# A change to a kernel

A Trainium2 kernel in Tile for eight cores. Each change is traced through the code before it is run; then its result is given, and at the end why.

## The inputs

From the reference program:

~~~python
D_MODEL = 2048
BATCH = 1
SEQ = 256
DEPTH = 1
CONV_CH = D_MODEL // 2
CONV_K = 31
HEAD_DIM = 128
HEADS_PER_GROUP = 4
DILATED_GROUPS = ((128, 1), (512, 4), (2048, 16))
N_GROUPS = len(DILATED_GROUPS)
N_ATTN_HEADS = HEADS_PER_GROUP * N_GROUPS
ATTN_WIDTH = N_ATTN_HEADS * HEAD_DIM
ATTN_OUT_WIDTH = HEADS_PER_GROUP * HEAD_DIM
BAND_BLOCK = 128
OFF_Q = 2 * CONV_CH
OFF_K = OFF_Q + ATTN_WIDTH
OFF_V = OFF_K + ATTN_WIDTH
OFF_G = OFF_V + ATTN_WIDTH
IN_COLS = OFF_G + 2 * D_MODEL
PEER_HEADS = 8
PEER_NKEYS = 128
PEER_EXPERTS = PEER_NKEYS * PEER_NKEYS
PEER_TOPK = 16
PEER_QDIM = 256
PEER_HALF = PEER_QDIM // 2
PEER_CHUNK = 128
EPS = 1e-6
kernel_name = "hybrid_conv_dilatedattn_peer_adaln"
_drawn_inputs = setup_float32
def setup_float32(seed: int = 0) -> dict:
    key = jax.random.key(0)
    ks = jax.random.split(key, 24)
    D, L = D_MODEL, DEPTH
    nrm = lambda k, shape, s: jax.random.normal(k, shape, jnp.float32) * s
    return {
        "x": nrm(ks[0], (BATCH, SEQ, D), 1.0),
        "c": nrm(ks[1], (BATCH, D), 1.0),
        "norm1_g": 1.0 + nrm(ks[2], (L, D), 0.02),
        "norm2_g": 1.0 + nrm(ks[3], (L, D), 0.02),
        "w_ada": nrm(ks[4], (L, D, 6 * D), 0.5 * D ** -0.5),
        "b_ada": nrm(ks[5], (L, 6 * D), 0.01),
        "w_in": nrm(ks[6], (L, D, IN_COLS), D ** -0.5),
        "conv_dw": nrm(ks[7], (L, CONV_K, CONV_CH), CONV_K ** -0.5),
        "conv_db": nrm(ks[8], (L, CONV_CH), 0.01),
        "conv_ln_g": 1.0 + nrm(ks[9], (L, CONV_CH), 0.02),
        "conv_ln_b": nrm(ks[10], (L, CONV_CH), 0.01),
        "w_conv_out": nrm(ks[11], (L, CONV_CH, D), CONV_CH ** -0.5),
        "b_conv_out": nrm(ks[12], (L, D), 0.01),
        "q_norm_g": 1.0 + nrm(ks[13], (L, N_ATTN_HEADS, HEAD_DIM), 0.02),
        "k_norm_g": 1.0 + nrm(ks[14], (L, N_ATTN_HEADS, HEAD_DIM), 0.02),
        "w_attn_o": nrm(ks[15], (L, ATTN_OUT_WIDTH, D), ATTN_OUT_WIDTH ** -0.5),
        "w_out": nrm(ks[16], (L, D, D), D ** -0.5),
        "peer_w_q": nrm(ks[17], (L, D, PEER_HEADS * PEER_QDIM), D ** -0.5),
        "peer_sub_keys": nrm(ks[18], (L, PEER_HEADS, 2, PEER_NKEYS, PEER_HALF), PEER_HALF ** -0.5),
        "peer_w_up": nrm(ks[19], (L, PEER_EXPERTS, D), D ** -0.5),
        "peer_w_down": nrm(ks[20], (L, PEER_EXPERTS, D), PEER_HEADS ** -0.5),
    }
def setup_float32(seed=0):
    import zlib
    import numpy as np
    out = dict(_drawn_inputs(seed))
    spreads = {}
    factors = {'norm1_g': 8.0,
     'norm2_g': 22.509,
     'b_ada': 6.273,
     'conv_db': 35.296,
     'conv_ln_g': 25.219,
     'conv_ln_b': 52.955,
     'b_conv_out': 37.258,
     'q_norm_g': 8.0,
     'k_norm_g': 8.0}
    for name, (base, spread) in spreads.items():
        noise = np.random.default_rng([zlib.crc32(name.encode()), seed]).standard_normal(out[name].shape)
        drawn = base * np.exp(spread * noise) if base else spread * noise
        out[name] = __import__('jax').numpy.asarray(drawn.astype(out[name].dtype))
    for name, factor in factors.items():
        out[name] = (out[name] * factor).astype(out[name].dtype)
    return out
def setup_inputs():
    return {k: jnp.asarray(v).astype(jnp.bfloat16) for k, v in setup_float32(0).items()}
~~~

## The kernel

This version passes the check below. Parts that the changes do not touch are left out, as marked.

~~~python
import contextlib
import concourse.bass as bass
from concourse import mybir
from concourse.masks import make_identity
G8 = [list(range(8))]
E8 = ("core_a", "core_b", "hbm")
F32 = mybir.dt.float32
F16 = mybir.dt.float16
BF = mybir.dt.bfloat16
I32 = mybir.dt.int32
U32 = mybir.dt.uint32
A = mybir.ActivationFunctionType
O = mybir.AluOpType
AX = mybir.AxisListType
EPS = 1e-6
DEPTH = 4
OFF_Q, OFF_K, OFF_V, OFF_G = 2048, 3584, 5120, 6656
def input_shard_spec():
    return {
        "norm2_g": (None, E8),
        "conv_dw": (None, None, E8),
        "conv_db": (None, E8),
# ... lines 23 to 32 left out
    }
def exchange(tc, items):
    with tc.collective(replica_groups=G8, shared_outs=[it[0] for it in items], sems=len(items)) as cc:
        incs = []
        for sem, (o, i, kind, pat) in zip(cc.sems, items):
            incs.append(cc.remote_dma_broadcast_einops(o, i, remote_sem=sem, **{kind: pat}))
        return [cc.wait_inc(sem, inc, acquire=[it[0]]) for sem, inc, it in zip(cc.sems, incs, items)]
def kernel(tc, ins, outs):
    nc = tc.nc
    ET = mybir.EngineType
    with tc.manual_schedule(engines={ET.PE, ET.DVE, ET.Activation}):
        _body(tc, ins, outs)
def _body(tc, ins, outs):
    nc = tc.nc
    V, S, P, T = nc.vector, nc.scalar, nc.gpsimd, nc.tensor
    flight, holds = [], []
    def behind(i, other, why):
        tc.add_manual_dep(i.ins, other.ins.name, mybir.DependencyInfo(mybir.DependencyClass.Sync, mybir.DependencyReason.DATA), reason=why)
    depth = [DEPTH]
    def load(out, in_):
        i = nc.sync.dma_start(out=out, in_=in_)
        if len(flight) >= depth[0]:
            behind(i, flight[-depth[0]], "load depth")
        while holds:
            behind(i, holds.pop(), "exchange first")
        flight.append(i)
    def rsqrt(o, x_, tmp, n):
        V.tensor_single_scalar(tmp[:, 0:n].bitcast(I32), x_.bitcast(I32), 1, op=O.arith_shift_right)
        V.tensor_scalar(o.bitcast(I32), tmp[:, 0:n].bitcast(I32), -1.0, 1597463007.0, op0=O.mult, op1=O.add)
        for _ in range(2):
            V.tensor_tensor(tmp[:, 0:n], o, o, op=O.mult)
            V.scalar_tensor_tensor(tmp[:, 0:n], tmp[:, 0:n], -0.5, x_, op0=O.mult, op1=O.mult)
            V.scalar_tensor_tensor(o, tmp[:, 0:n], 1.5, o, op0=O.add, op1=O.mult)
# ... lines 66 to 70 left out
    with contextlib.ExitStack() as es:
        cst = es.enter_context(tc.sbuf_pool(name="cst", bufs=1))
        big = es.enter_context(tc.sbuf_pool(name="big", bufs=1))
        upp = es.enter_context(tc.sbuf_pool(name="upp", bufs=1))
        act = es.enter_context(tc.sbuf_pool(name="act", bufs=1))
        sm = es.enter_context(tc.sbuf_pool(name="sm", bufs=1))
        ps = es.enter_context(tc.psum_pool(name="ps", bufs=1))
        K = 1024
        def pa(name, bufs=4):
            return ps.tile([128, 512], F32, name=name, tag="a", bufs=bufs)
        def ptr(name, dt=F16):
            return ps.tile([128, 1024], dt, name=name, tag="t", bufs=2)
        def pss(name, shape=(128, 512), dt=F32):
            return ps.tile(list(shape), dt, name=name, tag="s", bufs=2)
        cT = cst.tile([128, 16], BF, name="cT")
        nc.sync.dma_start(out=cT[:], in_=ins["c"][0].rearrange("(p j) -> p j", p=128))
        xv = ins["x"][0].rearrange("(a p) d -> p a d", p=128)
        x = act.tile([128, 2, 2048], BF, name="x", offset=0)
        wada = ins["w_ada"][0].rearrange("(p j) n -> p j n", p=128)
        ada = [upp.tile([128, 16, 256], BF, name=f"ada{c}", offset=c * 8 * K) for c in range(6)]
        def load_ada(c):
            for h in range(4):
                load(ada[c][:, h * 4:h * 4 + 4], wada[:, h * 4:h * 4 + 4, bass.ds(pid * 256 + c * 2048, 256)])
        for a_ in range(2):
# ... lines 95 to 97 left out
        vecA = cst.tile([16, 128], BF, name="vecA")
        sdma(out=vecA[:], in_=ins["norm1_g"][0].rearrange("(j p) -> j p", p=128))
        bad = cst.tile([6, 256], BF, name="bad")
# ... lines 101 to 103 left out
        win = ins["w_in"][0].rearrange("(k p) n -> p k n", p=128)
        def load_w(dst, col, w=256, step=4):
            for h in range(0, 16, step):
                load(dst[:, h:h + step], win[:, h:h + step, bass.ds(col, w)])
        wg = big.tile([128, 2, 16, 128], BF, name="wg", offset=0)
        wqk = big.tile([128, 16, 512], BF, name="wqk", offset=8 * K)
        wv = big.tile([128, 16, 256], BF, name="wv", offset=24 * K)
        wgt = big.tile([128, 2, 16, 256], BF, name="wgt", offset=32 * K)
# ... lines 112 to 114 left out
        vec = cst.tile([42, 128], BF, name="vec")
# ... lines 116 to 123 left out
        skey = sm.tile([128, 2, 128], BF, name="skey")
# ... lines 125 to 130 left out
        wao = big.tile([128, 4, 256], BF, name="wao", offset=60 * K)
        load(wao[:], ins["w_attn_o"][0].rearrange("(r p) n -> p r n", p=128))
        wco = big.tile([128, 8, 256], BF, name="wco", offset=56 * K)
        for h in range(2):
            load(wco[:, h * 4:h * 4 + 4], ins["w_conv_out"][0].rearrange("(r p) n -> p r n", p=128)[:, h * 4:h * 4 + 4])
        xo = sm.tile([128, 2, 256], BF, name="xo")
# ... lines 137 to 140 left out
        wo = big.tile([128, 16, 256], BF, name="wo", offset=48 * K)
        for h in range(4):
            load(wo[:, h * 4:h * 4 + 4], ins["w_out"][0].rearrange("(k p) n -> p k n", p=128)[:, h * 4:h * 4 + 4])
        wq = sm.tile([128, 16, 256], BF, name="wq")
        for h in range(4):
            load(wq[:, h * 4:h * 4 + 4], ins["peer_w_q"][0].rearrange("(p k) n -> p k n", p=128)[:, h * 4:h * 4 + 4])
        id32 = cst.tile([128, 128], F32, name="id32")
        make_identity(nc, id32[:])
        iota = cst.tile([128, 128], F16, name="iota")
        P.iota(iota[:], pattern=[[1, 128]], base=0, channel_multiplier=0, allow_small_or_imprecise_dtypes=True)
        dist = act.tile([128, 512], I32, name="dist", offset=24 * K)
        P.iota(dist[:].rearrange("p (a b) -> p a b", a=2), pattern=[[128, 2], [-1, 256]], base=0, channel_multiplier=1)
        id16 = cst.tile([128, 128], F16, name="id16")
        V.tensor_copy(id16[:], id32[:])
        idb = cst.tile([128, 128], BF, name="idb")
        V.tensor_copy(idb[:], id32[:])
        ones = cst.tile([128, 128], F32, name="ones")
        V.memset(ones[:], 1.0)
        wrm = cst.tile([128, 512], BF, name="wrm")
        V.memset(wrm[:], 0.5)
        def warm(n):
            pw = pa("pw")
            for _ in range(n):
                T.matmul(pw[:], idb[:], wrm[:], start=True, stop=True)
        u = sm.tile([128, 286], F16, name="u")
        V.memset(u[:, 0:30], 0.0)
        th = sm.tile([128, 16], F32, name="th")
        S.activation(th[:], cT[:], A.Tanh, scale=0.5)
        sc_ = sm.tile([128, 16], F32, name="sc_")
        V.scalar_tensor_tensor(sc_[:], th[:], 1.0, cT[:], op0=O.add, op1=O.mult)
        sil = cst.tile([128, 16, 2], F16, name="sil")
        V.tensor_scalar(sil[:, :, 0], sc_[:], 0.5, None, op0=O.mult)
        V.scalar_tensor_tensor(sil[:, :, 1], sc_[:], 0.5, sil[:, :, 0], op0=O.mult, op1=O.subtract)
        xss = sm.tile([128, 2, 2], F32, name="xss")
        xn = act.tile([128, 2, 2048], F16, name="xn", offset=8 * K)
        xsc = act.tile([128, 2, 1024], F32, name="xsc", offset=16 * K)
        for a_ in range(2):
# ... lines 178 to 180 left out
        xr = sm.tile([128, 2], F32, name="xr")
        xs1 = sm.tile([128, 2], F32, name="xs1")
        rtmp = sm.tile([128, 8], F32, name="rtmp")
# ... lines 184 to 186 left out
        for a_ in range(2):
# ... lines 188 to 190 left out
        for ct in range(2):
            T.transpose(vpa[:, 64 + 6 * ct:70 + 6 * ct], bad[:, ct * 128:(ct + 1) * 128], idb[0:6, 0:6])
        vTA = cst.tile([128, 28], F32, name="vTA")
# ... lines 194 to 197 left out
        mod = cst.tile([128, 6, 2], F32, name="mod")
        def gemv(chs, name):
            n = len(chs)
            gp = pss(name)
            for i, c in enumerate(chs):
                for j in range(16):
                    for ct in range(2):
                        T.matmul(gp[:, (i * 2 + ct) * 2:(i * 2 + ct) * 2 + 2], ada[c][:, j, ct * 128:(ct + 1) * 128],
                                 sil[:, j, :], start=(i == 0 and j == 0 and ct == 0), stop=(j == 15), skip_group_check=True)
            gv = gp[:, 0:4 * n].rearrange("p (c t) -> p c t", t=2)
            c0 = chs[0]
            mv = mod[:, c0:c0 + n, :].rearrange("p a b -> p (a b)")
            V.tensor_copy(mv, gv[:, :, 0])
            V.tensor_tensor(mv, mv, gv[:, :, 1], op=O.add)
            V.tensor_tensor(mod[:, c0:c0 + n, :], mod[:, c0:c0 + n, :], bada[:, c0:c0 + n, :], op=O.add)
        gemv([0, 1], "gp1")
        xT = []
        for q in range(4):
            pt = ps.tile([128, 4, 256], F16, name=f"xT{q}", tag="a", bufs=4)
# ... lines 217 to 220 left out
        m1r = sm.tile([128, 8, 4], F32, name="m1r")
        exchange(tc, [(m1r[:], mod[:, 0:2, :].rearrange("p a b -> p (a b)"), "repeat", "R p f -> S p R f")])
        a1 = sm.tile([128, 16], F32, name="a1")
# ... lines 224 to 226 left out
        hT = act.tile([128, 16, 256], F16, name="hT", offset=16 * K)
# ... lines 228 to 234 left out
        vT = cst.tile([128, 42], F32, name="vT")
        qkg = cst.tile([128, 2], F32, name="qkg")
        lnh = cst.tile([128, 2], F32, name="lnh")
        skT = cst.tile([128, 2, 128], BF, name="skT")
        dg = upp.tile([128, 31, 128], BF, name="dg", offset=48 * K)
        def columns():
            vps = ptr("vps", BF)
            T.transpose(vps[:, 0:42], vec[:], idb[0:42, 0:42])
            V.tensor_copy(vT[:], vps[:, 0:42])
            V.scalar_tensor_tensor(qkg[:], vT[:, 38:40], 128.0 ** -0.5, vT[:, 40:42], op0=O.mult, op1=O.mult)
            V.tensor_scalar(lnh[:], vT[:, 32:34], 0.5, None, op0=O.mult)
            for k in range(31):
                P.tensor_scalar(dg[:, k, :], idb[:], vT[:, k:k + 1], 0.5, op0=O.mult, op1=O.mult)
        msk = act.tile([128, 3, 512], F32, name="msk", offset=26 * K)
        dtmp = act.tile([128, 512], I32, name="dtmp", offset=32 * K)
# ... lines 250 to 255 left out
        bias = upp.tile([128, 2, 256], F32, name="bias", offset=62 * K)
        V.tensor_scalar(bias[:].rearrange("p a b -> p (a b)"), msk[:, bass.ds(grp, 1), :].rearrange("p a b -> p (a b)"),
                        1e30, -1e30, op0=O.mult, op1=O.add)
        qss = sm.tile([128, 2, 4], F32, name="qss")
        qn = upp.tile([128, 2, 512], F16, name="qn", offset=56 * K)
        vv = sm.tile([128, 2, 256], F16, name="vv")
        sq_ = sm.tile([128, 2, 128], F32, name="sq_")
        qr = sm.tile([128, 2, 4], F32, name="qr")
        pqk = []
        for a_ in range(2):
            pqk.append(pa(f"pqk{a_}"))
        for a_ in range(2):
# ... lines 268 to 274 left out
        for a_ in range(2):
# ... lines 276 to 278 left out
        for a_ in range(2):
# ... lines 280 to 291 left out
        pg = pa("pg")
        def glu(i):
            for k in range(16):
                T.matmul(pg[:, i * 256:(i + 1) * 256], wg[:, i, k, :], hT[:, k, :], start=(k == 0), stop=(k == 15))
        glu(0)
        glu(1)
        tg = sm.tile([128, 256], F32, name="tg")
        S.activation(tg[:], pg[:, 256:512], A.Tanh, scale=0.5)
        qkT = act.tile([128, 4, 256], F16, name="qkT", offset=32 * K)
        ptq = [ptr("ptq0"), ptr("ptq1")]
        for a_ in range(2):
# ... lines 303 to 308 left out
        md = sm.tile([128, 8], F32, name="md")
        mdv = md[:].rearrange("p (a j t) -> p a j t", a=2, j=2)
        nm = sm.tile([128, 4], F32, name="nm")
        sb_ = act.tile([128, 4, 256], F32, name="sb_", offset=28 * K)
        pr = upp.tile([128, 4, 256], F16, name="pr", offset=58 * K)
        prT = upp.tile([128, 4, 256], F16, name="prT", offset=60 * K)
        def score(ix):
            a_, j = ix // 2, ix % 2
            p_ = pss(f"psc{ix}")
            T.matmul(p_[:, 0:256], qkT[:, j, a_ * 128:(a_ + 1) * 128], qkT[:, 2 + j, :], start=True, stop=True)
            V.tensor_tensor(sb_[:, ix, :], p_[:, 0:256], bias[:, a_, :], op=O.add)
            V.reduce_max(mdv[:, a_, j, 0:1], sb_[:, ix, :], axis=AX.X)
            V.tensor_scalar(nm[:, ix:ix + 1], mdv[:, a_, j, 0:1], -1.0, None, op0=O.mult)
            S.activation(pr[:, ix, :], sb_[:, ix, :], A.Exp, bias=nm[:, ix:ix + 1], accum_out=mdv[:, a_, j, 1:2])
        def probT(ix):
            a_ = ix // 2
            pt = ptr(f"ptp{ix}")
            for kk in range(a_ + 1):
                T.transpose(pt[:, kk * 128:(kk + 1) * 128], pr[:, ix, kk * 128:(kk + 1) * 128], id16[:])
            S.copy(prT[:, ix, 0:(a_ + 1) * 128], pt[:, 0:(a_ + 1) * 128])
        def attnv(ix):
            a_, j = ix // 2, ix % 2
            for kk in range(a_ + 1):
                T.matmul(po[:, ix * 128:(ix + 1) * 128], prT[:, ix, kk * 128:(kk + 1) * 128], vv[:, kk, j * 128:(j + 1) * 128],
                         start=(kk == 0), stop=(kk == a_))
        tgt = act.tile([128, 4, 256], F32, name="tgt", offset=24 * K)
        pgt = [pa("pgt0"), None]
        def gate(i, ct):
            for k in range(16):
                T.matmul(pgt[i][:, ct * 256:(ct + 1) * 256], wgt[:, i, k, ct * 128:(ct + 1) * 128], hT[:, k, :],
                         start=(k == 0), stop=(k == 15))
        pc = pa("pc")
        def conv(k0, k1):
            for k in range(k0, k1):
                T.matmul(pc[:, 0:256], dg[:, k, :], u[:, k:k + 256], start=(k == 0), stop=(k == 30))
# ... lines 344 to 348 left out
        mdr = sm.tile([128, 8, 8], F32, name="mdr")
        exchange(tc, [(mdr[:], md[:], "repeat", "R p f -> S p R f")])
        conv(16, 31)
        cv = big.tile([128, 2, 256], F32, name="cv", offset=0)
# ... lines 353 to 358 left out
        cst_s = big.tile([1, 512], F32, name="cst_s", offset=2 * K)
        V.tensor_copy(cst_s[:], pst[:])
        str_ = big.tile([8, 512], F32, name="str_", offset=4 * K)
# ... lines 362 to 369 left out
        M = sm.tile([128, 2, 4], F32, name="M")
        V.tensor_tensor(M[:], m6[:, 0, :, :, 0], m6[:, 1, :, :, 0], op=O.max)
        V.tensor_tensor(M[:], M[:], m6[:, 2, :, :, 0], op=O.max)
        ex = sm.tile([128, 3, 2, 4], F32, name="ex")
# ... lines 374 to 376 left out
        zs = sm.tile([128, 3, 2, 4], F32, name="zs")
        for g in range(3):
            V.tensor_tensor(zs[:, g], ex[:, g], m6[:, g, :, :, 1], op=O.mult)
        zz = sm.tile([128, 2, 4], F32, name="zz")
# ... lines 381 to 383 left out
        fo = sm.tile([128, 4], F32, name="fo")
        V.tensor_tensor(fo[:], ex[:].rearrange("p g b c -> p (g b) c")[:, bass.ds(unit, 1), :].rearrange("p a c -> p (a c)"),
                        zz[:, bass.ds(par, 1), :].rearrange("p a c -> p (a c)"), op=O.mult)
        of = sm.tile([128, 4, 128], F16, name="of")
# ... lines 388 to 390 left out
        for a_ in range(2):
# ... lines 392 to 394 left out
        st = sm.tile([128, 2, 2], F32, name="st")
        V.tensor_scalar(st[:].rearrange("p a b -> p (a b)"), pls[:, 0:4], 1.0 / 1024, None, op0=O.mult)
        m2 = sm.tile([128, 2], F32, name="m2")
# ... lines 398 to 400 left out
        lnr = sm.tile([128, 4], F32, name="lnr")
# ... lines 402 to 407 left out
        oT = sm.tile([128, 512], F16, name="oT")
        S.copy(oT[:], pot[:, 0:512])
        orr = act.tile([128, 8, 512], F16, name="orr", offset=8 * K)
# ... lines 411 to 415 left out
        ln1 = big.tile([128, 256], F32, name="ln1", offset=6 * K)
# ... lines 417 to 419 left out
        ln2 = big.tile([128, 256], F32, name="ln2", offset=7 * K)
        S.activation(ln2[:], ln1[:], A.Tanh)
        uf = sm.tile([128, 256], F16, name="uf")
        V.scalar_tensor_tensor(uf[:], ln2[:], 1.0, ln1[:], op0=O.add, op1=O.mult)
        ur = act.tile([128, 8, 256], F16, name="ur", offset=0)
# ... lines 425 to 430 left out
        mg = sm.tile([128, 2, 256], F16, name="mg")
        yc = act.tile([128, 512], F32, name="yc", offset=4 * K)
        ya = act.tile([128, 512], F32, name="ya", offset=6 * K)
        pya = pa("pya")
        for ct in range(2):
            for r in range(6):
                for j in range(2):
                    T.matmul(pya[:, ct * 256:(ct + 1) * 256], wao[:, (r % 2) * 2 + j, ct * 128:(ct + 1) * 128],
                             orr[:, r, j * 256:(j + 1) * 256], start=(r == 0 and j == 0), stop=(r == 5 and j == 1))
        for ct in range(2):
            V.tensor_scalar(yc[:, ct * 256:(ct + 1) * 256], tgt[:, ct, :], 1.0, vT[:, 36 + ct:37 + ct], op0=O.add, op1=O.mult)
        V.scalar_tensor_tensor(ya[:], tgt[:, 2:4, :].rearrange("p a b -> p (a b)"), 1.0, pya[:], op0=O.add, op1=O.mult)
        V.tensor_tensor(ya[:], ya[:], yc[:], op=O.add)
        pyc = pa("pyc")
        for ct in range(2):
# ... lines 446 to 450 left out
        mr = act.tile([128, 2, 8, 256], F16, name="mr", offset=16 * K)
        arrived = exchange(tc, [(mr[:, ct], mg[:, ct, :], "repeat", "R p f -> S p R f") for ct in range(2)])
        raw = []
        def load_up(q):
            off = (8, 16, 24, 32, 40, 0, 56, 48)[q] * K
            if q in PEQ:
                t = big.tile([128, 2, 2048], BF, name=f"upr{q}", offset=off)
                raw.append(t)
                for i in range(2):
                    for h in range(2):
                        e = q * 2 + i
                        load(t[:, i, h * 1024:(h + 1) * 1024], ins["peer_w_up"][0, e * 128:(e + 1) * 128, h * 1024:(h + 1) * 1024])
                return
            t = big.tile([128, 8, 512], BF, name=f"upr{q}", offset=off)
            raw.append(t)
            for b in range(4):
                load(t[b * 32:(b + 1) * 32], ins["peer_w_up"][0, q * 256:(q + 1) * 256, b * 512:(b + 1) * 512].rearrange("(g e) f -> e g f", g=8))
        upT = []
        PEQ = (3,)
        def up_turn():
            e = len(upT)
            if e // 2 in PEQ:
                t = upp.tile([128, 16, 128], BF, name=f"upT{e}", offset=e * 4 * K)
                for h in range(2):
                    pt = ptr(f"ptu{e}_{h}", BF)
                    for k in range(8):
                        T.transpose(pt[:, k * 128:(k + 1) * 128], raw[e // 2][:, e % 2, h * 8 + k:2048:16], idb[:])
                    S.copy(t[:, h * 8:h * 8 + 8, :].rearrange("p a b -> p (a b)"), pt[:])
                upT.append([t[:, k, :] for k in range(16)])
                return
            t = upp.tile([128, 8, 4, 32], I32, name=f"upT{e}", offset=e * 4 * K)
            src = raw[e // 2][:, (e % 2) * 4:(e % 2) * 4 + 4, :].rearrange("p g f -> p (g f)").bitcast(I32)
            V.transpose(t[:].rearrange("p c g e -> p g c e"), src.rearrange("p (g i c) -> p g c i", g=4, i=32))
            v = t[:].rearrange("p c g e -> p (c g e)").bitcast(BF).rearrange("p (c n s) -> p c s n", c=8, s=2)
            upT.append([v[:, k // 2, k % 2, :] for k in range(16)])
# ... lines 486 to 490 left out
        modr = sm.tile([128, 2, 256], F32, name="modr")
        v2 = sm.tile([128, 2, 2], F32, name="v2")
        V.scalar_tensor_tensor(v2[:, 1], mod[:, 4, :], 1.0, vT[:, 34:36], op0=O.add, op1=O.mult)
        V.tensor_scalar(v2[:, 0], mod[:, 2, :], 0.5, None, op0=O.mult)
        vh = sm.tile([128, 2, 2, 2], F16, name="vh")
# ... lines 496 to 508 left out
        for ct in range(2):
            T.matmul(psh[0:1, ct * 128:(ct + 1) * 128], mod[:, 3, ct:ct + 1], id32[:], start=True, stop=True)
        shr = sm.tile([1, 256], F32, name="shr")
        S.copy(shr[:], psh[0:1, 0:256])
        ptm = pa("ptm")
        x1 = sm.tile([128, 2, 256], F32, name="x1")
        xq = act.tile([128, 2, 256], F32, name="xq", offset=10 * K)
        xa = sm.tile([128, 2, 256], F16, name="xa")
        ss = sm.tile([128, 2], F32, name="ss")
        x1q = act.tile([128, 2, 256], F32, name="x1q", offset=6 * K)
        ga2 = act.tile([128, 256], F32, name="ga2", offset=12 * K)
        xoa = act.tile([128, 2, 256], F32, name="xoa", offset=13 * K)
        V.tensor_tensor(ga2[:], modr[:, 0, :], modr[:, 1, :], op=O.mult)
        V.tensor_tensor(xoa[:], xo[:], modr[:, 1, :].unsqueeze(1).to_broadcast([128, 2, 256]), op=O.mult)
        for a_ in range(2):
# ... lines 524 to 533 left out
        sh16 = sm.tile([16, 16], F16, name="sh16")
        S.copy(sh16[:], psh[0:16, 256:272])
        xaT = act.tile([16, 16, 256], F16, name="xaT", offset=8 * K)
        pxt = [ps.tile([128, 4, 256], F16, name=f"pxt{q}", tag="ta"[q // 2], bufs=(2, 4)[q // 2]) for q in range(4)]
        for a_ in range(2):
            for k in range(16):
                T.transpose(pxt[k // 4][0:16, k % 4, a_ * 128:(a_ + 1) * 128], xa[:, a_, k:256:16], id16[:])
        for q in range(4):
            if q % 2 == 0:
                V.tensor_copy(xaT[:, q * 4:q * 4 + 4, :], pxt[q][0:16])
            else:
                S.copy(xaT[:, q * 4:q * 4 + 4, :], pxt[q][0:16])
        ssr = sm.tile([128, 8, 2], F32, name="ssr")
        sh2r = sm.tile([128, 16], F16, name="sh2r")
        xr2 = act.tile([128, 16, 256], F16, name="xr2", offset=0)
        arrived = exchange(tc, [(ssr[:], ss[:], "repeat", "R p f -> S p R f"),
                      (sh2r[:], sh16[:], "repeat", "R p f -> S (R p) f")]
                 + [(xr2[:, h * 8:h * 8 + 8].rearrange("p k t -> p (k t)"), xaT[:, h * 8:h * 8 + 8].rearrange("p k t -> p (k t)"),
                     "repeat", "R p f -> S (R p) f") for h in range(2)])
        warm(12)
        st2 = sm.tile([128, 2], F32, name="st2")
        V.reduce_sum(st2[:], ssr[:].rearrange("p r a -> p a r"), axis=AX.X)
        r2 = sm.tile([128, 2], F32, name="r2")
        V.tensor_scalar(st2[:], st2[:], 1.0 / 2048, EPS, op0=O.mult, op1=O.add)
        rsqrt(r2[:], st2[:], rtmp, 2)
        up_turn()
        up_turn()
        pnb = pss("pnb")
        for a_ in range(2):
            T.matmul(pnb[:, a_ * 128:(a_ + 1) * 128], r2[:, a_:a_ + 1].to_broadcast([128, 128]), id32[:], start=True, stop=True)
        warm(6)
        rs = sm.tile([128, 256], F16, name="rs")
        V.tensor_copy(rs[:], pnb[:, 0:256])
        h2 = act.tile([128, 16, 258], F16, name="h2", offset=24 * K)
        V.tensor_copy(h2[:, :, 256], sh2r[:])
        for q in range(4):
            V.tensor_tensor(h2[:, q * 4:q * 4 + 4, 0:256], xr2[:, q * 4:q * 4 + 4, :], rs[:].unsqueeze(1).to_broadcast([128, 4, 256]), op=O.mult)
        holds.append(arrived[-1])
        for q in range(4, 8):
            load_up(q)
            if q == 4:
                load_ada(5)
        for _ in range(2):
            up_turn()
        qT = sm.tile([128, 2, 256], F16, name="qT")
        qb = sm.tile([128, 2], F32, name="qb")
# ... lines 580 to 585 left out
        sc = act.tile([128, 4, 128], F32, name="sc", offset=12 * K)
        psc = pa("pscore")
        for a_ in range(2):
# ... lines 589 to 592 left out
        ga = act.tile([128, 16, 256], F16, name="ga", offset=16 * K)
        ub = sm.tile([128, 16], F32, name="ub")
        def up(e):
            p_ = pa(f"pu{e}")
            for k in range(16):
                T.matmul(p_[:, 0:257], upT[e][k], h2[:, k, 0:257], start=(k == 0), stop=(k == 15))
            S.copy(ub[:, e:e + 1], p_[:, 256:257])
            S.activation(ga[:, e, :], p_[:, 0:256], A.Gelu, bias=ub[:, e:e + 1])
        sct = sm.tile([128, 2, 128], F32, name="sct")
        tv = sm.tile([128, 4, 16], F32, name="tv")
        ti = sm.tile([128, 4, 16], U32, name="ti")
# ... lines 604 to 620 left out
        tf = sm.tile([128, 4, 16], F16, name="tf")
        V.tensor_copy(tf[:], ti[:])
        lst = act.tile([16, 3, 256], F16, name="lst", offset=14 * K)
        cand = act.tile([128, 2, 16, 16], F32, name="cand", offset=8 * K)
        cdt = act.tile([128, 2, 256], F32, name="cdt", offset=10 * K)
        top = sm.tile([128, 2, 16], F32, name="top")
        ci = sm.tile([128, 2, 16], U32, name="ci")
        for a_ in range(2):
# ... lines 629 to 631 left out
        for a_ in range(2):
            V.max(top[:, a_, 0:8], cf[a_])
        for a_ in range(2):
            V.match_replace(out=cdt[:, a_], in_to_replace=top[:, a_, 0:8], in_values=cf[a_], imm_value=-3e38)
        for a_ in range(2):
            V.max(top[:, a_, 8:16], cdt[:, a_])
        ee = sm.tile([128, 2, 16], F32, name="ee")
        e2 = sm.tile([128, 2, 16], F32, name="e2")
        es_ = sm.tile([128, 2], F32, name="es_")
        V.tensor_tensor(ee[:], top[:], top[:, :, 0:1].to_broadcast([128, 2, 16]), op=O.subtract)
        S.activation(ee[:], ee[:], A.Tanh, scale=0.5)
        for a_ in range(2):
# ... lines 644 to 647 left out
        cij = sm.tile([128, 2, 2, 16], U32, name="cij")
        V.tensor_single_scalar(cij[:, 0], ci[:], 4, op=O.logical_shift_right)
        V.tensor_single_scalar(cij[:, 1], ci[:], 15, op=O.bitwise_and)
        cfl = sm.tile([128, 2, 32], F16, name="cfl")
        V.tensor_copy(cfl[:], cij[:].rearrange("p i a k -> p i (a k)"))
        oh = sm.tile([128, 2, 32, 16], F16, name="oh")
        ef = sm.tile([128, 2, 32], F32, name="ef")
# ... lines 655 to 663 left out
        pk = sm.tile([128, 3, 2, 16], F16, name="pk")
# ... lines 665 to 669 left out
        V.reciprocal(es_[:], es_[:])
        V.tensor_tensor(pk[:, 2], ee[:], es_[:].unsqueeze(2).to_broadcast([128, 2, 16]), op=O.mult)
        up(6)
        pl = ptr("pl")
# ... lines 674 to 677 left out
        lr = sm.tile([128, 3, 32], F16, name="lr")
        exchange(tc, [(lr[:], lst[:], "rearrange", "R k c (S t) -> S (R k) c t")])
        up_turn()
        up(7)
        up(8)
        gemv([5], "gp5")
        idg = sm.tile([128, 2, 128], F16, name="idg")
        for ct in range(2):
            S.activation(idg[:, ct, :], id32[:], A.Identity, scale=mod[:, 5, ct:ct + 1])
        lrf = sm.tile([128, 3, 32], F32, name="lrf")
        V.tensor_copy(lrf[:], lr[:])
        oh1 = upp.tile([128, 32, 128], F16, name="oh1", offset=0)
        oh2 = upp.tile([128, 32, 128], F16, name="oh2", offset=8 * K)
        gs = upp.tile([128, 8, 16, 32], F16, name="gs", offset=16 * K)
        gr = upp.tile([128, 8, 16, 32], F16, name="gr", offset=24 * K)
        osq = sm.tile([128, 2, 4, 128], F16, name="osq")
        def onehots(q):
            for t in range(q * 4, q * 4 + 4):
                V.tensor_scalar(oh1[:, t, :], iota[:], lrf[:, 0, t:t + 1], lrf[:, 2, t:t + 1], op0=O.is_equal, op1=O.mult)
                if q in (0, 1, 2, 7):
                    S.activation(osq[:, q % 2, t % 4, :], iota[:], A.Square, scale=-1.0, bias=lrf[:, 1, t:t + 1])
                else:
                    (P if q in (3, 4, 5, 6) else V).tensor_scalar(oh2[:, t, :], iota[:], lrf[:, 1, t:t + 1], None, op0=O.is_equal)
            if q in (0, 1, 2, 7):
                S.activation(oh2[:, q * 4:q * 4 + 4, :].rearrange("p a b -> p (a b)"), osq[:, q % 2].rearrange("p a b -> p (a b)"),
                             A.Relu, scale=-1.0, bias=ones[:, 0:1])
        qorder = (0, 3, 1, 4, 2, 5, 7, 6)
        def outer(n):
            q = qorder[n]
            p_ = pss(f"pG{q}")
            for i in range(4):
                T.matmul(p_[:, i * 128:(i + 1) * 128], oh2[:, q * 4 + i, :], oh1[:, q * 4 + i, :], start=True, stop=True)
            dst = gs[:, :, :, q * 4:q * 4 + 4].rearrange("p s n t -> p t (s n)")
            if n % 2:
                V.tensor_copy(dst, p_[:].rearrange("p (t n) -> p t n", t=4))
            else:
                S.copy(dst, p_[:].rearrange("p (t n) -> p t n", t=4))
        for q, e in zip(qorder, (None, 9, None, 10, None, 11, None, None)):
            onehots(q)
            if e is not None:
                up_turn()
                up(e)
        up_turn()
        outer(0)
        outer(1)
        up(12)
        up_turn()
        for n in (2, 3, 4):
            outer(n)
        up(13)
        up_turn()
        for n in (5, 6, 7):
            outer(n)
        up_turn()
        exchange(tc, [(gr[:].rearrange("p s n t -> p s (n t)"), gs[:].rearrange("p s n t -> p s (n t)"), "rearrange", "R P S F -> S P R F")])
        up(14)
        up(15)
        wd = []
        for q in range(8):
            t = big.tile([128, 2, 2048], BF, name=f"wd{q}", offset=(8, 16, 24, 32, 40, 0, 56, 48)[q] * K)
# ... lines 738 to 742 left out
        for a_ in range(2):
# ... lines 744 to 746 left out
        ov = out[0].rearrange("(a p) (r f) -> p a r f", p=128, r=8)
        sp, rp, fr = [], [], []
        for a_ in range(2):
            sp.append(upp.tile([128, 2, 8, 128], F16, name=f"sp{a_}", offset=(32 + a_ * 4) * K))
            rp.append(upp.tile([128, 2, 8, 128], F16, name=f"rp{a_}", offset=(40 + a_ * 4) * K))
            fr.append(upp.tile([128, 8, 256], BF, name=f"fr{a_}", offset=(48 + a_ * 4) * K))
        def put(a_, s, p_):
            dst = sp[a_][:, s // 2, s % 2 * 4:s % 2 * 4 + 4].rearrange("p r t -> p (r t)")
            if s % 2:
                V.tensor_copy(dst, p_[:])
            else:
                S.copy(dst, p_[:])
        def scatter(a_, cts):
            exchange(tc, [(rp[a_][:, ct], sp[a_][:, ct], "rearrange", "R P S F -> S P R F") for ct in cts])
        def dcol(s, i):
            return ((s % 2 * 4 + i) * 2 + s // 2) * 128
        def finish(a_):
            pf = pss(f"pf{a_}")
            for ct in range(2):
                for r in range(8):
                    T.matmul(pf[:, ct * 128:(ct + 1) * 128], rp[a_][:, ct, r, :], idg[:, ct, :], start=(r == 0), stop=(r == 7))
            fs = sm.tile([128, 256], BF, name=f"fs{a_}")
            V.tensor_tensor(fs[:], pf[:, 0:256], x1[:, a_, :], op=O.add)
            exchange(tc, [(fr[a_][:], fs[:], "repeat", "R p f -> S p R f")])
            nc.sync.dma_start(out=ov[:, a_], in_=fr[a_][:])
        pd = [pa(f"pd0_{s}") for s in range(4)]
        for e in range(16):
            for s in range(4):
                for i in range(4):
                    d = dcol(s, i)
                    T.matmul(pd[s][:, i * 128:(i + 1) * 128], wd[e][:, d:d + 128], ga[:, e, 0:128],
                             start=(e == 0 and i == 0), stop=(e == 15), skip_group_check=True)
        for s in range(4):
            put(0, s, pd[s])
        scatter(0, (0, 1))
        for s in range(4):
            p_ = pa(f"pd1_{s}")
            for i in range(4):
                d = dcol(s, i)
                for e in range(16):
                    T.matmul(p_[:, i * 128:(i + 1) * 128], wd[e][:, d:d + 128], ga[:, e, 128:256],
                             start=(e == 0), stop=(e == 15))
            put(1, s, p_)
            if s == 1:
                finish(0)
            if s % 2:
                scatter(1, (s // 2,))
        finish(1)
~~~

## The check

Each version is built for the chip and then run in the instruction-level simulator with its race detector on. The run must end, and the outputs must be finite and agree with the reference within bounds. A version can fail by a data race, a semaphore race, a deadlock, NaN or inf, wrong values, a read of memory that it has not written, or a refusal by the build. The simulator fills memory that was never written with NaN and refuses most reads of bytes that still belong to an earlier tile. Tile gives a tile its slot at its first write; tiles of one tag take their slots in the order in which the code first writes them, while other ready work may be reordered; a deadlock over slots is found when the kernel is built. The race detector takes semaphore waits and drains, with what follows from them, as order. Queue order serves between TensorE's matmuls and transposes, except in the row-tile case below; on another engine it does not order a compute instruction's write after an earlier compute instruction's read, whatever the distance. It also counts as data races, when nothing orders them, two engines on one PSUM bank and 32-partition quadrant, reads included; two matmuls from different row tiles of one tiling mode into one bank and quadrant; and two Pool instructions in which different Q7 cores both read or both write the same 16 partitions, the cores being counted from each operand's start partition. A wait on an engine's compute instruction covers its earlier compute instructions. Most reads of SBUF or PSUM bytes last written under another tensor's name are refused, padding included.

## Change 1, to the kernel above

~~~diff
--- before.py
+++ after.py
@@ -40,7 +40,7 @@
 def kernel(tc, ins, outs):
     nc = tc.nc
     ET = mybir.EngineType
-    with tc.manual_schedule(engines={ET.PE, ET.DVE, ET.Activation}):
+    with tc.manual_schedule(engines={ET.PE, ET.DVE, ET.Activation, ET.SP}):
         _body(tc, ins, outs)
 def _body(tc, ins, outs):
     nc = tc.nc
@@ -87,7 +87,7 @@
         xv = ins["x"][0].rearrange("(a p) d -> p a d", p=128)
         x = act.tile([128, 2, 2048], BF, name="x", offset=0)
         wada = ins["w_ada"][0].rearrange("(p j) n -> p j n", p=128)
-        ada = [upp.tile([128, 16, 256], BF, name=f"ada{c}", offset=c * 8 * K) for c in range(6)]
+        ada = [upp.tile([128, 16, 256], BF, name=f"ada{c}", offset=c * 8 * K) for c in range(5)]
         def load_ada(c):
             for h in range(4):
                 load(ada[c][:, h * 4:h * 4 + 4], wada[:, h * 4:h * 4 + 4, bass.ds(pid * 256 + c * 2048, 256)])
@@ -141,7 +141,7 @@
         wo = big.tile([128, 16, 256], BF, name="wo", offset=48 * K)
         for h in range(4):
             load(wo[:, h * 4:h * 4 + 4], ins["w_out"][0].rearrange("(k p) n -> p k n", p=128)[:, h * 4:h * 4 + 4])
-        wq = sm.tile([128, 16, 256], BF, name="wq")
+        wq = sm.tile([128, 16, 256], BF, name="wq", tag="wq")
         for h in range(4):
             load(wq[:, h * 4:h * 4 + 4], ins["peer_w_q"][0].rearrange("(p k) n -> p k n", p=128)[:, h * 4:h * 4 + 4])
         id32 = cst.tile([128, 128], F32, name="id32")
@@ -431,12 +431,15 @@
         mg = sm.tile([128, 2, 256], F16, name="mg")
         yc = act.tile([128, 512], F32, name="yc", offset=4 * K)
         ya = act.tile([128, 512], F32, name="ya", offset=6 * K)
+        osum = sm.tile([128, 2, 512], F16, name="osum")
+        o3 = orr[:, 0:6, :].rearrange("p (g b) f -> p g b f", b=2)
+        V.tensor_tensor(osum[:], o3[:, 0], o3[:, 1], op=O.add)
+        V.tensor_tensor(osum[:], osum[:], o3[:, 2], op=O.add)
         pya = pa("pya")
         for ct in range(2):
-            for r in range(6):
-                for j in range(2):
-                    T.matmul(pya[:, ct * 256:(ct + 1) * 256], wao[:, (r % 2) * 2 + j, ct * 128:(ct + 1) * 128],
-                             orr[:, r, j * 256:(j + 1) * 256], start=(r == 0 and j == 0), stop=(r == 5 and j == 1))
+            for h in range(4):
+                T.matmul(pya[:, ct * 256:(ct + 1) * 256], wao[:, h, ct * 128:(ct + 1) * 128],
+                         osum[:, h // 2, h % 2 * 256:(h % 2 + 1) * 256], start=(h == 0), stop=(h == 3))
         for ct in range(2):
             V.tensor_scalar(yc[:, ct * 256:(ct + 1) * 256], tgt[:, ct, :], 1.0, vT[:, 36 + ct:37 + ct], op0=O.add, op1=O.mult)
         V.scalar_tensor_tensor(ya[:], tgt[:, 2:4, :].rearrange("p a b -> p (a b)"), 1.0, pya[:], op0=O.add, op1=O.mult)
@@ -533,48 +536,46 @@
             T.matmul(psh[0:16, 256 + k:257 + k], shr[:, k:256:16], ones[0:1, 0:1], start=True, stop=True)
         sh16 = sm.tile([16, 16], F16, name="sh16")
         S.copy(sh16[:], psh[0:16, 256:272])
-        xaT = act.tile([16, 16, 256], F16, name="xaT", offset=8 * K)
-        pxt = [ps.tile([128, 4, 256], F16, name=f"pxt{q}", tag="ta"[q // 2], bufs=(2, 4)[q // 2]) for q in range(4)]
-        for a_ in range(2):
+        xaT = act.tile([16, 2, 16, 128], F16, name="xaT", offset=8 * K)
+        for a_ in range(2):
+            pxt = [ps.tile([128, 8, 128], F16, name=f"pxt{a_}{h}", tag="ta"[a_], bufs=(2, 4)[a_]) for h in range(2)]
             for k in range(16):
-                T.transpose(pxt[k // 4][0:16, k % 4, a_ * 128:(a_ + 1) * 128], xa[:, a_, k:256:16], id16[:])
-        for q in range(4):
-            if q % 2 == 0:
-                V.tensor_copy(xaT[:, q * 4:q * 4 + 4, :], pxt[q][0:16])
-            else:
-                S.copy(xaT[:, q * 4:q * 4 + 4, :], pxt[q][0:16])
+                T.transpose(pxt[k // 8][0:16, k % 8, :], xa[:, a_, k:256:16], id16[:])
+            V.tensor_copy(xaT[:, a_, 0:8, :], pxt[0][0:16])
+            S.copy(xaT[:, a_, 8:16, :], pxt[1][0:16])
         ssr = sm.tile([128, 8, 2], F32, name="ssr")
         sh2r = sm.tile([128, 16], F16, name="sh2r")
-        xr2 = act.tile([128, 16, 256], F16, name="xr2", offset=0)
-        arrived = exchange(tc, [(ssr[:], ss[:], "repeat", "R p f -> S p R f"),
-                      (sh2r[:], sh16[:], "repeat", "R p f -> S (R p) f")]
-                 + [(xr2[:, h * 8:h * 8 + 8].rearrange("p k t -> p (k t)"), xaT[:, h * 8:h * 8 + 8].rearrange("p k t -> p (k t)"),
-                     "repeat", "R p f -> S (R p) f") for h in range(2)])
-        warm(12)
+        xr2 = act.tile([128, 2, 16, 128], F16, name="xr2", offset=0)
+        arrived = exchange(tc, [(ssr[:], ss[:], "repeat", "R p f -> S p R f")]
+                           + [(xr2[:, a_].rearrange("p k t -> p (k t)"), xaT[:, a_].rearrange("p k t -> p (k t)"),
+                               "repeat", "R p f -> S (R p) f") for a_ in range(2)]
+                           + [(sh2r[:], sh16[:], "repeat", "R p f -> S (R p) f")])
+        warm(10)
         st2 = sm.tile([128, 2], F32, name="st2")
         V.reduce_sum(st2[:], ssr[:].rearrange("p r a -> p a r"), axis=AX.X)
         r2 = sm.tile([128, 2], F32, name="r2")
         V.tensor_scalar(st2[:], st2[:], 1.0 / 2048, EPS, op0=O.mult, op1=O.add)
         rsqrt(r2[:], st2[:], rtmp, 2)
-        up_turn()
-        up_turn()
         pnb = pss("pnb")
         for a_ in range(2):
             T.matmul(pnb[:, a_ * 128:(a_ + 1) * 128], r2[:, a_:a_ + 1].to_broadcast([128, 128]), id32[:], start=True, stop=True)
-        warm(6)
+        warm(4)
         rs = sm.tile([128, 256], F16, name="rs")
         V.tensor_copy(rs[:], pnb[:, 0:256])
         h2 = act.tile([128, 16, 258], F16, name="h2", offset=24 * K)
+        V.tensor_tensor(h2[:, :, 0:128], xr2[:, 0], rs[:, 0:128].unsqueeze(1).to_broadcast([128, 16, 128]), op=O.mult)
         V.tensor_copy(h2[:, :, 256], sh2r[:])
-        for q in range(4):
-            V.tensor_tensor(h2[:, q * 4:q * 4 + 4, 0:256], xr2[:, q * 4:q * 4 + 4, :], rs[:].unsqueeze(1).to_broadcast([128, 4, 256]), op=O.mult)
+        for q in range(2):
+            V.tensor_tensor(h2[:, q * 8:q * 8 + 8, 128:256], xr2[:, 1, q * 8:q * 8 + 8, :], rs[:, 128:256].unsqueeze(1).to_broadcast([128, 8, 128]), op=O.mult)
         holds.append(arrived[-1])
         for q in range(4, 8):
             load_up(q)
-            if q == 4:
-                load_ada(5)
-        for _ in range(2):
+        for _ in range(4):
             up_turn()
+        x1h = sm.tile([128, 2, 256], F16, name="x1h")
+        x1l = sm.tile([128, 2, 256], F16, name="x1l")
+        S.copy(x1h[:], x1[:])
+        P.tensor_tensor(x1l[:], x1[:], x1h[:], op=O.subtract)
         qT = sm.tile([128, 2, 256], F16, name="qT")
         qb = sm.tile([128, 2], F32, name="qb")
         for i in range(2):
@@ -598,6 +599,8 @@
                 T.matmul(p_[:, 0:257], upT[e][k], h2[:, k, 0:257], start=(k == 0), stop=(k == 15))
             S.copy(ub[:, e:e + 1], p_[:, 256:257])
             S.activation(ga[:, e, :], p_[:, 0:256], A.Gelu, bias=ub[:, e:e + 1])
+        ada.append(sm.tile([128, 16, 256], BF, name="ada5", tag="wq"))
+        load_ada(5)
         sct = sm.tile([128, 2, 128], F32, name="sct")
         tv = sm.tile([128, 4, 16], F32, name="tv")
         ti = sm.tile([128, 4, 16], U32, name="ti")
@@ -669,7 +672,6 @@
         V.reduce_sum(es_[:], ee[:], axis=AX.X)
         V.reciprocal(es_[:], es_[:])
         V.tensor_tensor(pk[:, 2], ee[:], es_[:].unsqueeze(2).to_broadcast([128, 2, 16]), op=O.mult)
-        up(6)
         pl = ptr("pl")
         for i in range(3):
             for a_ in range(2):
@@ -677,13 +679,11 @@
         V.tensor_copy(lst[:].rearrange("k c t -> k (c t)"), pl[0:16, 0:768])
         lr = sm.tile([128, 3, 32], F16, name="lr")
         exchange(tc, [(lr[:], lst[:], "rearrange", "R k c (S t) -> S (R k) c t")])
+        up(6)
+        up_turn()
         up_turn()
         up(7)
         up(8)
-        gemv([5], "gp5")
-        idg = sm.tile([128, 2, 128], F16, name="idg")
-        for ct in range(2):
-            S.activation(idg[:, ct, :], id32[:], A.Identity, scale=mod[:, 5, ct:ct + 1])
         lrf = sm.tile([128, 3, 32], F32, name="lrf")
         V.tensor_copy(lrf[:], lr[:])
         oh1 = upp.tile([128, 32, 128], F16, name="oh1", offset=0)
@@ -712,24 +712,25 @@
                 V.tensor_copy(dst, p_[:].rearrange("p (t n) -> p t n", t=4))
             else:
                 S.copy(dst, p_[:].rearrange("p (t n) -> p t n", t=4))
-        for q, e in zip(qorder, (None, 9, None, 10, None, 11, None, None)):
+        for q, e in zip(qorder, (None, None, None, 9, None, 10, None, 11)):
             onehots(q)
             if e is not None:
                 up_turn()
                 up(e)
-        up_turn()
-        outer(0)
-        outer(1)
-        up(12)
-        up_turn()
-        for n in (2, 3, 4):
-            outer(n)
-        up(13)
-        up_turn()
-        for n in (5, 6, 7):
+        for n in range(4):
             outer(n)
         up_turn()
+        up(12)
+        for n in range(4, 8):
+            outer(n)
+        while len(upT) < 16:
+            up_turn()
         exchange(tc, [(gr[:].rearrange("p s n t -> p s (n t)"), gs[:].rearrange("p s n t -> p s (n t)"), "rearrange", "R P S F -> S P R F")])
+        up(13)
+        gemv([5], "gp5")
+        idg = sm.tile([128, 2, 128], F16, name="idg")
+        for ct in range(2):
+            S.activation(idg[:, ct, :], id32[:], A.Identity, scale=mod[:, 5, ct:ct + 1])
         up(14)
         up(15)
         wd = []
@@ -744,51 +745,62 @@
             for h in range(2):
                 v = ga[:, h * 8:h * 8 + 8, a_ * 128:(a_ + 1) * 128].rearrange("p e (r t) -> p e r t", r=4)
                 V.tensor_tensor(v, v, gr[:, a_ * 4:a_ * 4 + 4, h * 8:h * 8 + 8, :].rearrange("p r e t -> p e r t"), op=O.mult)
-        ov = out[0].rearrange("(a p) (r f) -> p a r f", p=128, r=8)
+        chunks = [(0, 128), (128, 64), (192, 64)]
         sp, rp, fr = [], [], []
-        for a_ in range(2):
-            sp.append(upp.tile([128, 2, 8, 128], F16, name=f"sp{a_}", offset=(32 + a_ * 4) * K))
-            rp.append(upp.tile([128, 2, 8, 128], F16, name=f"rp{a_}", offset=(40 + a_ * 4) * K))
-            fr.append(upp.tile([128, 8, 256], BF, name=f"fr{a_}", offset=(48 + a_ * 4) * K))
-        def put(a_, s, p_):
-            dst = sp[a_][:, s // 2, s % 2 * 4:s % 2 * 4 + 4].rearrange("p r t -> p (r t)")
-            if s % 2:
-                V.tensor_copy(dst, p_[:])
-            else:
-                S.copy(dst, p_[:])
-        def scatter(a_, cts):
-            exchange(tc, [(rp[a_][:, ct], sp[a_][:, ct], "rearrange", "R P S F -> S P R F") for ct in cts])
-        def dcol(s, i):
-            return ((s % 2 * 4 + i) * 2 + s // 2) * 128
-        def finish(a_):
-            pf = pss(f"pf{a_}")
+        for c, (t0, n) in enumerate(chunks):
+            o_ = (0, 4, 6)[c]
+            sp.append(upp.tile([128, 2, 8, n], F16, name=f"sp{c}", offset=(32 + o_) * K))
+            rp.append(upp.tile([128, 2, 8, n], F16, name=f"rp{c}", offset=(40 + o_) * K))
+            fr.append(upp.tile([n, 8, 256], BF, name=f"fr{c}", offset=(48 + 4 * c) * K))
+        def scatter(c, cts):
+            exchange(tc, [(rp[c][:, ct], sp[c][:, ct], "rearrange", "R P S F -> S P R F") for ct in cts])
+        pf = {}
+        def begin(c):
+            t0, n = chunks[c]
+            pf[c] = pss(f"pf{c}")
+            for l, v in enumerate((x1h, x1l)):
+                T.matmul(pf[c][0:n, 0:256], id16[:, t0 % 128:t0 % 128 + n], v[:, t0 // 128, :], start=(l == 0), stop=False, skip_group_check=True)
+        def finish(c):
+            t0, n = chunks[c]
             for ct in range(2):
                 for r in range(8):
-                    T.matmul(pf[:, ct * 128:(ct + 1) * 128], rp[a_][:, ct, r, :], idg[:, ct, :], start=(r == 0), stop=(r == 7))
-            fs = sm.tile([128, 256], BF, name=f"fs{a_}")
-            V.tensor_tensor(fs[:], pf[:, 0:256], x1[:, a_, :], op=O.add)
-            exchange(tc, [(fr[a_][:], fs[:], "repeat", "R p f -> S p R f")])
-            nc.sync.dma_start(out=ov[:, a_], in_=fr[a_][:])
+                    T.matmul(pf[c][0:n, ct * 128:(ct + 1) * 128], rp[c][:, ct, r, :], idg[:, ct, :], start=False, stop=(r == 7), skip_group_check=True)
+            fs = sm.tile([n, 256], BF, name=f"fs{c}")
+            V.tensor_copy(fs[:], pf[c][0:n, 0:256])
+            exchange(tc, [(fr[c][:], fs[:], "repeat", "R p f -> S p R f")])
+            nc.sync.dma_start(out=out[0][t0:t0 + n, :].rearrange("p (r f) -> p r f", r=8), in_=fr[c][:])
+        def evac(k, o_, i_):
+            if k % 2:
+                V.tensor_copy(o_, i_)
+            else:
+                S.copy(o_, i_)
         pd = [pa(f"pd0_{s}") for s in range(4)]
         for e in range(16):
             for s in range(4):
                 for i in range(4):
-                    d = dcol(s, i)
+                    d = ((s % 2 * 4 + i) * 2 + s // 2) * 128
                     T.matmul(pd[s][:, i * 128:(i + 1) * 128], wd[e][:, d:d + 128], ga[:, e, 0:128],
                              start=(e == 0 and i == 0), stop=(e == 15), skip_group_check=True)
         for s in range(4):
-            put(0, s, pd[s])
+            evac(s, sp[0][:, s // 2, s % 2 * 4:s % 2 * 4 + 4].rearrange("p r t -> p (r t)"), pd[s][:])
+        begin(0)
         scatter(0, (0, 1))
-        for s in range(4):
-            p_ = pa(f"pd1_{s}")
-            for i in range(4):
-                d = dcol(s, i)
-                for e in range(16):
-                    T.matmul(p_[:, i * 128:(i + 1) * 128], wd[e][:, d:d + 128], ga[:, e, 128:256],
-                             start=(e == 0), stop=(e == 15))
-            put(1, s, p_)
-            if s == 1:
-                finish(0)
-            if s % 2:
-                scatter(1, (s // 2,))
-        finish(1)
+        for c in (1, 2):
+            t0, n = chunks[c]
+            for ct in range(2):
+                p_ = pa(f"pd{c}_{ct}")
+                for r in range(8):
+                    for e in range(16):
+                        T.matmul(p_[:, r * n:(r + 1) * n], wd[e][:, r * 256 + ct * 128:r * 256 + (ct + 1) * 128], ga[:, e, t0:t0 + n],
+                                 start=(e == 0), stop=(e == 15))
+                    if c == 2 and r == 0 and ct == 1:
+                        finish(1)
+                evac(ct, sp[c][:, ct].rearrange("p r t -> p (r t)"), p_[:])
+                if (c, ct) == (1, 0):
+                    finish(0)
+                    begin(1)
+                if c == 2 and ct == 0:
+                    begin(2)
+                    scatter(2, (0,))
+            scatter(c, (1,) if c == 2 else (0, 1))
+        finish(2)
~~~

### Trace

Step 1. The hunks in order.
- SP joins the engines of `manual_schedule`, so `nc.sync` DMAs keep code order.
- `ada` has five tiles. The sixth is appended later as `ada5`, in `sm` under tag "wq".
- `osum` [128,2,512] F16 is added and `pya` takes 4 matmuls per half.
- `xaT`, `pxt`, `xr2` and the `h2` build are split by token half. `sh2r` goes last in the exchange.
- Two `up_turn()` calls move after `h2`. `x1h` and `x1l` are added.
- `up(6)`, `gemv([5])` and the remaining turns move.
- The output is split into chunks of 128, 64 and 64 tokens. `x1` enters `pf` through PE.

Step 2. Can SP in code order close a cycle? In `big`, the early loads occupy wg 0–8K, wqk 8–24K, wv 24–32K, wgt 32–48K, wo 48–56K, wco 56–60K and wao 60–62K. None overlap, so none waits for a later reader. `load_up(4)` at 40K waits for wgt, q=5 at 0 for wg/cv/ln, q=6 at 56K for wco/wao, and q=7 at 48K for wo. Those readers precede it in the code. The load-depth edge and `holds` point backward too. The wd loads (inner lines left out) reuse the raw offsets after `while len(upT) < 16`, which is earlier. The output DMA waits for an exchange written just above it. All printed edges point backward on every core. The engine that issues a remote send is not shown.

Step 3. `ada5`: who frees the slot? Tag "wq" has bufs=1, and both tiles are [128,16,256] BF, 8 KiB. `load_ada(5)` stands after the qT loop and the score matmuls. The wq-reading lines (580–585) are left out; `qT`, their evident product, is declared above. `ada[5]` exists before `load_ada(5)` indexes it, and `c=5` addresses columns `pid*256+10240`. The later `gemv([5])` reads what these four loads write, and no printed line between uses `mod[:, 5]`.

Step 4. `osum`. `o3[:, g, b]` is orr[2g+b], so osum[b] = orr[b]+orr[2+b]+orr[4+b]. For h=3, wao[3] pairs with osum[1], columns 256:512. The old form had r%2=1, j=1, index 3: the same. The operands are SBUF F16 starting at partition 0, so the quadrants match. `start` at h=0 for ct=1 clears bits after ct=0 has finished, so its data survive. Rounding three values to F16 is small.

Step 5. Transposes. For a_=0 the two pxt take tag "t" (2 bufs); for a_=1 they take tag "a". Each is 8·128·2 = 2048 B, one bank. k=0 goes to pxt[0] slot 0, k=9 to pxt[1] slot 1, k=15 to slot 7. V reads bank pxt[0] and S reads pxt[1]: different banks, after the writing transposes. Each run is 128 elements, even, as the Trainium skill asks for 2-byte transposes into PSUM. xaT is 2·16·128·2 = 8 KiB at 8K, every byte written: k 0–7 by V, 8–15 by S.

Step 6. Arrival. xr2[:, a_] gets xaT[:, a_] at partition R*16+p, the former mapping. `h2[:, :, 0:128]` uses xr2[:,0] and rs 0:128. The two q trips fill 128:256 for k 0–7 and 8–15, and column 256 comes from sh2r. `up` reads 0:257, all written. `holds` now takes the wait of sh2r. Does the loss of the xr2 hold uncover a read? xr2 readers rest on the exchange's `acquire=[it[0]]`, separate from that hold, so it affects only load timing.

Step 7. Turn counts. Two plus two early turns became four. In the old code 8 turns followed up(6): 1+3+1+1+1+1. So the length is 8 there. Now two turns make 10 before up(7) and up(8). The loop turns give 11, 12 and 13 before up(9), up(10) and up(11). One more gives 14 before up(12), and the while reaches 16 before up(13). Every `upT[e]` exists. upT8/9 lie at 32–40K over ada4, and upT10/11 at 40–48K no longer lie over ada5. oh1/oh2/gs/gr at 0–32K cover upT0–7, whose last reader up(7) comes before `onehots`.

Step 8. PSUM tag "s" with `gemv([5])`: gp5 follows eight pG tiles, each evacuated by S or V in code order. Then pf0, pf1 and pf2 follow. `begin(2)` comes after `finish(0)`, whose V copy frees a slot, and before `finish(1)`. Two slots suffice. V reaches the pf0 copy before the evac of (1,1), so nothing blocks.

Step 9. Does pf accumulate properly? `begin` sets start on l=0 over columns 0:256. The Trainium skill says this clears the bank's bits and sets those written, and later matmuls without it add. l=1 and all 16 in `finish` have start False, and no other start targets that bank in between. For chunk 2, t0=192: id16[:, 64:128] with v[:,1] gives rows 64–127 of half 1 at partitions 0–63. `finish` writes the same 64. x1h+x1l restores x1 closely. Pool computes x1l from SBUF operands only, from partition 0, so core k keeps its own partitions.

Step 10. Output chunks. For n=64, r*n runs to 7·64+64 = 512, one bank. Each group ends before the next `start`, so finished data stay. wd column r*256+ct*128 equals the old ((s%2*4+i)*2+s//2)*128 for s=2ct+r//4. sp lies at 32, 36 and 38K, rp at 40, 44 and 46K, fr at 48, 52 and 56K; fr2 ends at 60K. All lie over upT8–14, read before. scatter(1) and finish(0) precede finish(1), and scatter(2,(0,)), scatter(2,(1,)) precede finish(2), so both halves of each rp arrive. Output rows 0–127, 128–191 and 192–255 cover all 256.

Step 11. Space. `sm` grows by osum 2048, x1h 1024, x1l 1024 and fs 512 = 4608 B. The printed tiles come roughly to big 65536, upp 65536, act 34816, cst 4900 and sm 35500 before the change. That makes about 206,300, then 210,900, against about 212,992. Left-out lines may hold tiles, so the total cannot be completed; the remaining 2 KiB is a risk, not a finding.

Step 12. Nothing printed breaks a rule. The riskiest new access is the start=False accumulation in `finish`, closed by `start=(l == 0)` in `begin` on the same bank. What remains open is space, and whichever left-out line meets SP's fixed order. The forecast is a pass.

Verdict before the run: it passes the check (chance of passing: 77 in 100).

### Result

The version passed the check.

## Why change 1 passed

A near version deadlocked:

~~~text
concourse.bass_interp.DeadlockException: Deadlock detected!
Tile upT10_1652 (needed by I-1653, InstStreamTranspose from kernel.py::486) is waiting for a slot of tag 'offset=40960 bytes=4096 bufs=1 align_bytes=32' of pool 'upp' (bufs=1); live tiles on the bytes of that tag's free slots: ada5_145.
Tile wd5_1947 (needed by I-1948, InstDMACopy from kernel.py::53) is waiting for a slot of tag 'offset=0 bytes=8192 bufs=1 align_bytes=32' of pool 'big' (bufs=1); all of that tag's slots are held by upr5_1235.
If the tiles on a line above must be live at the same time, raise bufs= for their tag or give some of them another tag.
[cut]
~~~

From that version to this one:

~~~diff
--- before.py
+++ after.py
@@ -88,5 +88,5 @@
         x = act.tile([128, 2, 2048], BF, name="x", offset=0)
         wada = ins["w_ada"][0].rearrange("(p j) n -> p j n", p=128)
-        ada = [upp.tile([128, 16, 256], BF, name=f"ada{c}", offset=c * 8 * K) for c in range(6)]
+        ada = [upp.tile([128, 16, 256], BF, name=f"ada{c}", offset=c * 8 * K) for c in range(5)]
         def load_ada(c):
             for h in range(4):
@@ -142,5 +142,5 @@
         for h in range(4):
             load(wo[:, h * 4:h * 4 + 4], ins["w_out"][0].rearrange("(k p) n -> p k n", p=128)[:, h * 4:h * 4 + 4])
-        wq = sm.tile([128, 16, 256], BF, name="wq")
+        wq = sm.tile([128, 16, 256], BF, name="wq", tag="wq")
         for h in range(4):
             load(wq[:, h * 4:h * 4 + 4], ins["peer_w_q"][0].rearrange("(p k) n -> p k n", p=128)[:, h * 4:h * 4 + 4])
@@ -571,6 +571,4 @@
         for q in range(4, 8):
             load_up(q)
-            if q == 4:
-                load_ada(5)
         for _ in range(4):
             up_turn()
@@ -602,4 +600,6 @@
             S.copy(ub[:, e:e + 1], p_[:, 256:257])
             S.activation(ga[:, e, :], p_[:, 0:256], A.Gelu, bias=ub[:, e:e + 1])
+        ada.append(sm.tile([128, 16, 256], BF, name="ada5", tag="wq"))
+        load_ada(5)
         sct = sm.tile([128, 2, 128], F32, name="sct")
         tv = sm.tile([128, 4, 16], F32, name="tv")
~~~

The fragile place is the life of `ada5`. This change moves `gemv([5], "gp5")` behind `while len(upT) < 16: up_turn()`, so every `upT` tile is written before the last reader of `ada5`. In the near version `ada5` still stood in `upp` at 5·8K = 40960, the bytes of `upT10` and `upT11` (10·4K). So the DVE transpose that first writes `upT10` waits for `ada5` to be released, and PE, DVE and Activation keep code order. The release needs the PE matmuls of `gemv([5])`, queued behind `up(10)`, which reads `upT10`.

The message names that pair: `upT10_1652` waits on live `ada5_145`. Its second line likely follows, since `upr5` is read by the stuck turns 10 and 11.

Here `ada.append(sm.tile([128, 16, 256], BF, name="ada5", tag="wq"))` puts `ada5` in the slot of `wq`, whose use ends earlier. `range(5)` and the `load_ada(5)` moved behind the append complete it.

The original kernel also had `ada5` at 40K, but ran `gemv([5])` when only `upT0` to `upT8` existed.

The deciding rule is in the message and in the manual order of the code: what releases a slot's old tile may not stand, in queue order, behind an instruction that needs the slot's next tile.

On a chip. No chip run of this version is shown, and a pass in the simulator leaves that open.

The trace in hindsight. The forecast was right. Step 7 decided it with "upT10/11 at 40–48K no longer lie over ada5", and step 3 found the new slot behind `wq`. Step 7 did not spell out the cycle that the old offset would have made, and step 12 named the accumulation in `finish` as the riskiest access instead. The `wq` readers in step 3 (580–585) are left out, so its release rested on `qT` being their product; the pass settles it. Step 11's sum, about 210,900 of about 212,800 bytes, could not be completed from the printed lines; the build settles that it fits. The pass also settles step 2's doubt about SP in code order.

To carry over. When a reader is moved later on an in-order engine, check which tiles overlay the bytes it reads and whether any of them is first written, or needed by that engine, before the moved reader.
